# A change to a kernel

A Trainium2 kernel in Tile. Each change is traced through the code before it is run; then its result is given, and at the end why.

## The inputs

From the reference program:

~~~python
D_MODEL = 1024
BATCH = 1
SEQ = 2048
DEPTH = 1
DEC_BATCH = 8
DEC_SEQ = 16
PAST_LEN = 1024
CHUNK = 64
D_MIX = D_MODEL
D_POOL = D_MIX // 4
D_GMLP = (D_MIX - D_POOL) // 2
D_CONV = D_MIX - D_POOL - D_GMLP
POOL_WINDOWS = (2, 4, 8, 16)
N_POOL_GROUPS = len(POOL_WINDOWS)
POOL_GROUP = D_POOL // N_POOL_GROUPS
POOL_CTX = max(POOL_WINDOWS) - 1
GMLP_CHUNK = 128
GMLP_HEADS = 4
GMLP_HEAD_DIM = D_GMLP // GMLP_HEADS
CONV_WIDTH = 31
CONV_CTX = CONV_WIDTH - 1
COL_SIZES = (D_POOL, D_POOL, D_GMLP, D_GMLP, D_GMLP, D_CONV, D_CONV, D_CONV)
D_IN = sum(COL_SIZES)
SPLITS = tuple(int(s) for s in np.cumsum(COL_SIZES)[:-1])
ALPHA = (2 * DEPTH) ** 0.25
BETA = (8 * DEPTH) ** -0.25
LN_EPS = 1e-5
kernel_name = 'hybrid_pool_gmlp_conformer_stream_step'
_first_inputs = setup_inputs
_narrow_inputs = setup_inputs
~~~

The reference program's inputs, by name, type and shape:

~~~text
x_prompt: float32 [1, 2048, 1024]
x_sample: float32 [8, 16, 1024]
state_pool: float32 [1, 8, 15, 256]
state_conv: float32 [1, 8, 30, 384]
w_in: float32 [1, 1024, 2816]
pool_w: float32 [1, 4, 64, 64]
pool_scale: float32 [1, 256]
gmlp_ln_g: float32 [1, 384]
gmlp_ln_b: float32 [1, 384]
gmlp_w: float32 [1, 4, 128, 128]
gmlp_b: float32 [1, 4, 128]
conv_w: float32 [1, 31, 384]
conv_b: float32 [1, 384]
conv_ln_g: float32 [1, 384]
conv_ln_b: float32 [1, 384]
conv_pw_w: float32 [1, 384, 384]
conv_pw_b: float32 [1, 384]
w_out: float32 [1, 1024, 1024]
b_out: float32 [1, 1024]
ln_g: float32 [1, 1024]
ln_b: float32 [1, 1024]
~~~

## The kernel

This version passes the check below.

~~~python
import heapq
from contextlib import ExitStack
import concourse.bass as bass
import concourse.tile as tile
from concourse import mybir
from concourse._compat import with_exitstack
from concourse.masks import make_identity
F32 = mybir.dt.float32
F32R = mybir.dt.float32r
AF = mybir.ActivationFunctionType
ALU = mybir.AluOpType
D = 1024
P = 128
KT = D // P
SEQ = 2048
NB, TS = 8, 16
NTILE = SEQ // P + 1
POOLC, CONVC = 15, 30
TAPS = 31
ALPHA = 2.0 ** 0.25
EPS = 1e-5
COL = {"a": 0, "ga": 256, "u": 512, "v": 896, "gb": 1280, "c1": 1664, "c2": 2048, "gc": 2432}
GROUPS = [
    [("c2", 0), ("c1", 0), ("c2", 1)],
    [("c1", 1), ("c2", 2), ("c1", 2)],
    [("ga", 0), ("a", 0)],
    [("ga", 1), ("a", 1)],
    [("v", 0), ("v", 1), ("v", 2)],
    [("gb", 0), ("gb", 1), ("gb", 2)],
    [("u", 0), ("u", 1), ("u", 2)],
    [("gc", 0), ("gc", 1), ("gc", 2)],
]
BLOCKS = [list(range(0, 6)), list(range(6, 12)), list(range(12, 17))]
TMAX = 768
TAILQ = 9
RING, STAGE = 6, 4
START = 6.0
WARM = 10
STEP = 3.9
CST = {}
_n = 0
for _name, _w in [("cb", 3), ("clg", 3), ("clb", 3), ("pwb", 3), ("psc", 2), ("bs", 4), ("bss", 4),
                  ("invw", 2), ("mask", 2), ("cnt", 32), ("cw", 3 * TAPS)]:
    CST[_name] = (_n, _n + _w)
    _n += _w
NCST = _n
def splits(total):
    tiles = total // P
    n = -(-tiles // 3)
    out, t = [], 0
    for i in range(n):
        w = -(-(tiles - t) // (n - i))
        out.append((t * P, w * P))
        t += w
    return out
@with_exitstack
def encoder_kernel(ctx: ExitStack, tc: tile.TileContext, a):
    nc = tc.nc
    PS = bass.MemoryType.PSUM
    const = ctx.enter_context(tc.tile_pool(name="const", bufs=1))
    core = ctx.enter_context(tc.tile_pool(name="core", bufs=1))
    psm = ctx.enter_context(tc.tile_pool(name="psm", bufs=6, space=PS))
    pst = ctx.enter_context(tc.tile_pool(name="pst", bufs=2, space=PS))
    dram = ctx.enter_context(tc.tile_pool(name="dram", bufs=1, space=bass.MemoryType.DRAM))
    ctx.enter_context(tc.manual_schedule())
    class Clock:
        pe = START
        dve = 0.0
        seq = 0
    events, fill = [], []
    def after(us, fn):
        Clock.seq += 1
        heapq.heappush(events, (Clock.pe + us, Clock.seq, fn))
    def run_fill():
        while fill and Clock.dve < Clock.pe:
            fill.pop(0)[1]()
    def drain(tag=None):
        while fill and (tag is None or any(t == tag for t, _ in fill)):
            fill.pop(0)[1]()
    def poll(us):
        Clock.pe += us
        while events and events[0][0] <= Clock.pe:
            heapq.heappop(events)[2]()
        run_fill()
    def flush():
        while events:
            heapq.heappop(events)[2]()
    class Vector:
        def __getattr__(self, name):
            fn = getattr(nc.vector, name)
            def call(*args, **kw):
                size = kw["in_"] if name.startswith("bn") else kw["out"] if "out" in kw else args[0]
                n = 1
                for d in size.shape[1:]:
                    n *= d
                over = 0.13 if name == "scalar_tensor_tensor" else 0.07
                Clock.dve += over + n / (1920 if name == "tensor_scalar" else 960)
                return fn(*args, **kw)
            return call
    vec = Vector()
    warm = const.tile([P, 1], F32, name="warm")
    nc.vector.memset(warm, 0.0)
    nc.scalar.activation(out=warm, in_=warm, func=AF.Silu)
    mhalf = const.tile([P, 1], F32, name="mhalf")
    nc.gpsimd.memset(mhalf, -0.5)
    ring = {}
    def split(hi, lo, src, then=None):
        nc.scalar.copy(hi, src)
        def low():
            vec.tensor_tensor(out=lo, in0=src, in1=hi.bitcast(F32), op=ALU.subtract)
            if then is not None:
                then()
        if ring.get("ready"):
            after(1.0, low)
        else:
            low()
    def stage():
        return core.tile([P, TMAX], F32, tag="stage", bufs=STAGE, name="stage")
    class Piece:
        def __init__(self, key, src, cols):
            self.key, self.n, self.cols = key, src.shape[1], cols
            self.st = stage()[:, :self.n * cols].rearrange("p (k c) -> p k c", k=self.n)
            nc.sync.dma_start(out=self.st, in_=src)
        def split(self, then=None):
            hi = core.tile([P, 2, 384], F32R, tag="whi", bufs=RING, name="whi")
            lo = core.tile([P, 2, 384], F32R, tag="wlo", bufs=RING, name="wlo")
            split(hi[:, :self.n, :self.cols], lo[:, :self.n, :self.cols], self.st, then)
            ring.setdefault(self.key, []).append((hi, lo))
    def wslice(key, k, c0, n):
        hi, lo = ring[key][k // 2]
        return hi[:, k % 2, c0:c0 + n], lo[:, k % 2, c0:c0 + n]
    def mm3(outs, kdim=KT, hook=None):
        for k in range(kdim):
            for ps, lhs, rhs in outs:
                lh, ll = lhs(k)
                rh, rl = rhs(k)
                nc.tensor.matmul(ps, lh, rh, start=(k == 0), stop=False)
                nc.tensor.matmul(ps, lh, rl, start=False, stop=False)
                nc.tensor.matmul(ps, ll, rh, start=False, stop=(k == kdim - 1))
            if hook is not None:
                hook(k)
            poll(sum(3 * (o[0].shape[-1] / 2400 + 0.0025) for o in outs))
        Clock.dve = max(Clock.dve, Clock.pe)
    gofs = []
    o = 0
    for g in GROUPS:
        gofs.append(o)
        o += len(g) * P * KT
    def w_in(key, g):
        w = len(GROUPS[g]) * P
        v = a["w_in"][:, gofs[g]:gofs[g] + KT * w].rearrange("p (k c) -> p k c", k=KT)
        return [lambda k0=k0: Piece(key, v[:, k0:k0 + 2, :], w) for k0 in range(0, KT, 2)]
    xhi = [None] * (KT // 2)
    xlo = [None] * (KT // 2)
    class XRow:
        def __init__(self, b, k):
            self.k, self.T = k, len(BLOCKS[b]) * P
            t0 = BLOCKS[b][0] * P
            self.st = stage()[:, :self.T]
            nc.sync.dma_start(out=self.st, in_=a["xT"][k * P:(k + 1) * P, t0:t0 + self.T])
        def split(self, then=None):
            kp, h = divmod(self.k, 2)
            if h == 0:
                xhi[kp] = core.tile([P, 2, TMAX], F32R, tag=f"xhi{kp}", name=f"xhi{kp}")
                xlo[kp] = core.tile([P, 2, TMAX], F32R, tag=f"xlo{kp}", name=f"xlo{kp}")
            split(xhi[kp][:, h, :self.T], xlo[kp][:, h, :self.T], self.st, then)
    def xslice(k, t0, n):
        return xhi[k // 2][:, k % 2, t0:t0 + n], xlo[k // 2][:, k % 2, t0:t0 + n]
    wz = const.tile([P, 512], mybir.dt.bfloat16, name="wz")
    nc.gpsimd.memset(wz, 0.0)
    wps = pst.tile([P, 512], F32, tag="tr", name="wps")
    for _ in range(WARM):
        nc.tensor.matmul(wps, wz[:, 0:P], wz, start=True, stop=True)
    wg = w_in((0, 0), 0)
    wv = a["w_in"][:, 0:KT * 384].rearrange("p (k c) -> p k c", k=KT)
    w0 = stage().rearrange("p (k c) -> p k c", k=2)
    whi0 = core.tile([P, 2, 384], F32R, tag="whi", bufs=RING, name="whi")
    wlo0 = core.tile([P, 2, 384], F32R, tag="wlo", bufs=RING, name="wlo")
    ring[0, 0] = [(whi0, wlo0)]
    rows = []
    for k in range(2):
        nc.sync.dma_start(out=w0[:, k, :], in_=wv[:, k, :])
        rows.append(XRow(0, k))
    w1 = wg[1]()
    for k in range(2):
        nc.vector.tensor_copy(whi0[:, k, :], w0[:, k, :])
        nc.vector.tensor_tensor(out=wlo0[:, k, :], in0=w0[:, k, :], in1=whi0[:, k, :].bitcast(F32),
                                op=ALU.subtract)
        rows[k].split()
    w1.split()
    for k in range(2, KT, 2):
        rows = [XRow(0, k), XRow(0, k + 1)]
        if k < 6:
            w1 = wg[k // 2 + 1]()
        for r in rows:
            r.split()
        if k < 6:
            w1.split()
    cst = const.tile([P, NCST], F32, name="cst")
    nc.sync.dma_start(out=cst, in_=a["cst"])
    def C(name, j=0, n=1):
        return cst[:, CST[name][0] + j:CST[name][0] + j + n]
    ident = const.tile([P, P], F32, name="ident")
    make_identity(nc, ident)
    cw = const.tile([P, 3 * TAPS], F32, name="cw")
    nc.vector.tensor_scalar_mul(cw, C("cw", 0, 3 * TAPS), 0.5)
    vg = const.tile([P, 384], F32, name="vg")
    vb = const.tile([P, 384], F32, name="vb")
    wst = const.tile([P, 4, P], F32, name="wst_c")
    wss = const.tile([P, 4, P], F32, name="wss_c")
    pw = const.tile([P, 2, P], F32, name="poolw")
    nc.gpsimd.memset(wss, 0.0)
    nc.gpsimd.memset(pw, 0.0)
    def load_v():
        nc.sync.dma_start(out=vg, in_=a["gmlp_ln_g"].partition_broadcast(P))
        nc.sync.dma_start(out=vb, in_=a["gmlp_ln_b"].partition_broadcast(P))
        nc.sync.dma_start(out=wst, in_=a["gw"])
    def load_pool():
        for j in range(2):
            for h in range(2):
                r = slice(h * 64, h * 64 + 64)
                nc.sync.dma_start(out=pw[r, j, r], in_=a["pool_w"][2 * j + h])
    def load_small():
        for i in range(NB):
            r = slice(i * TS, (i + 1) * TS)
            nc.sync.dma_start(out=wss[r, :, r], in_=a["gw"][0:TS, :, 0:TS])
    def keep_lower(w):
        nc.gpsimd.affine_select(out=w, in_=w, compare_op=ALU.is_ge, fill=0.0, base=0,
                                pattern=[[0, 4], [1, P]], channel_multiplier=-1)
    after(12, load_pool)
    after(32, load_v)
    after(45, lambda: keep_lower(wst))
    after(130, load_small)
    after(145, lambda: keep_lower(wss))
    mixd = [dram.tile([P, D], F32, name=f"mix{i}") for i in range(NTILE)]
    halo_a = const.tile([P, 2, POOLC], F32, name="halo_a")
    halo_c = const.tile([P, 3, CONVC], F32, name="halo_c")
    nc.gpsimd.memset(halo_a, 0.0)
    nc.gpsimd.memset(halo_c, 0.0)
    cp = ctx.enter_context(tc.tile_pool(name="convp", bufs=1))
    tmp_cm = tc.tile_pool(name="tmp", bufs=1, reuse_waits="tile")
    tmp = tmp_cm.__enter__()
    exts = cp.tile([P, 3, NB, CONVC + TS], F32, name="cexts")
    aexts = tmp.tile([P, 2, NB, POOLC + TS], F32, name="aexts")
    def load_states():
        for j in range(3):
            nc.sync.dma_start(out=exts[:, j, :, 0:CONVC], in_=a["state_conv"][j * P:(j + 1) * P])
        for j in range(2):
            nc.sync.dma_start(out=aexts[:, j, :, 0:POOLC], in_=a["state_pool"][j * P:(j + 1) * P])
    def double_states():
        nc.gpsimd.tensor_scalar(exts[:, :, :, 0:CONVC], exts[:, :, :, 0:CONVC], 2.0, 0.0,
                                op0=ALU.mult, op1=ALU.add)
    after(240, load_states)
    after(255, double_states)
    def stats(src, npiece, nm, then):
        st = const.tile([P, npiece, 6], F32, tag=f"st{npiece}", bufs=4, name=nm + "st")
        for i in range(npiece):
            vec.bn_stats(out=st[:, i, :], in_=src(i))
        mv = const.tile([P, 2], F32, tag="mv", bufs=4, name=nm + "mv")
        vec.bn_aggr(out=mv, in_=st.rearrange("p a b -> p (a b)"))
        def rest():
            r = rstd(mv, nm)
            after(1.2, lambda: then(*r))
        after(1.0, rest)
    def rstd(mv, nm):
        rs = const.tile([P, 1], F32, tag="rs", bufs=4, name=nm + "rs")
        nc.gpsimd.tensor_scalar(rs, mv[:, 1:2], 1.0, EPS, op0=ALU.mult, op1=ALU.add)
        nc.gpsimd.tensor_tensor(out=rs, in0=rs, in1=mhalf, op=ALU.pow)
        nm_ = const.tile([P, 1], F32, tag="nm", bufs=4, name=nm + "nm")
        nc.gpsimd.tensor_scalar(nm_, mv[:, 0:1], rs, -1.0, op0=ALU.mult, op1=ALU.mult)
        return rs, nm_
    def normalise(out, src, rs, nm_):
        nc.scalar.activation(out=out, in_=src, func=AF.Identity, scale=rs, bias=nm_)
    pwhi = const.tile([P, 3, 384], F32R, name="pwhi")
    pwlo = const.tile([P, 3, 384], F32R, name="pwlo")
    def load_pw():
        st = [stage()[:, :384] for _ in range(3)]
        for k in range(3):
            nc.sync.dma_start(out=st[k], in_=a["conv_pw_w"][k * P:(k + 1) * P, :])
        for k in range(3):
            split(pwhi[:, k, :], pwlo[:, k, :], st[k])
    conv_state = {}
    def prompt_width(b):
        return min(len(BLOCKS[b]), SEQ // P - BLOCKS[b][0]) * P
    def c_in(b, todo, wkey, hook=None):
        T, Tp = len(BLOCKS[b]) * P, prompt_width(b)
        runs, pss = [], {}
        for what, j, c0 in todo:
            if what == "c2":
                drain(j)
                ext = cp.tile([P, CONVC + TMAX], F32, tag=f"cext{j}", name=f"cext{j}")
                conv_state[(b, "ext", j)] = ext
                nc.gpsimd.tensor_copy(ext[:, 0:CONVC], halo_c[:, j, :])
            for t0, n in splits(T):
                ps = psm.tile([P, 512], F32, tag="mm", name="ps_c")
                pss[(what, j, t0)] = ps
                runs.append((ps[:, :n], lambda k, c0=c0: wslice(wkey, k, c0, P),
                             lambda k, t0=t0, n=n: xslice(k, t0, n)))
        if len(todo) > 1:
            mm3(runs)
        for what, j, c0 in todo:
            ext = conv_state[(b, "ext", j)]
            for t0, n in splits(T):
                if len(todo) == 1:
                    mm3([runs.pop(0)], hook=hook if t0 > 0 else None)
                ps = pss[(what, j, t0)]
                m = max(min(n, Tp - t0), 0)
                pieces = []
                if m > 0:
                    pieces.append((ext[:, CONVC + t0:CONVC + t0 + m], ps[:, :m]))
                if m < n:
                    pieces.append((exts[:, j, :, CONVC:], ps[:, m:n].rearrange("p (b t) -> p b t", b=NB)))
                for e, p in pieces:
                    if what == "c2":
                        nc.scalar.activation(out=e, in_=p, func=AF.Tanh, scale=0.5)
                    else:
                        vec.scalar_tensor_tensor(out=e, in0=e, scalar=1.0, in1=p,
                                                       op0=ALU.add, op1=ALU.mult)
            if what == "c1":
                nc.gpsimd.tensor_copy(halo_c[:, j, :], ext[:, Tp:Tp + CONVC])
                if conv_state.get("held") is None:
                    conv(b, j)
                else:
                    conv_state["held"].append(lambda j=j: conv(b, j))
    def conv(b, j):
        T, Tp = len(BLOCKS[b]) * P, prompt_width(b)
        ext = conv_state[(b, "ext", j)]
        acc = cp.tile([P, TMAX], F32, tag=f"acc{j}", name=f"acc{j}")
        conv_state[(b, "acc", j)] = acc
        parts = [(acc[:, 0:Tp], lambda k: ext[:, k:k + Tp])]
        if T > Tp:
            parts.append((acc[:, Tp:T].rearrange("p (b t) -> p b t", b=NB),
                          lambda k: exts[:, j, :, k:k + TS]))
        def tap(k, out, src):
            w = cw[:, j * TAPS + k:j * TAPS + k + 1]
            if k == 0:
                vec.tensor_scalar(out, src(k), w, C("cb", j), op0=ALU.mult, op1=ALU.add)
            else:
                vec.scalar_tensor_tensor(out=out, in0=src(k), scalar=w, in1=out, op0=ALU.mult, op1=ALU.add)
        for k in range(TAPS):
            for out, src in parts:
                fill.append((j, lambda k=k, out=out, src=src: tap(k, out, src)))
        if T > Tp:
            def states():
                ns = cp.tile([P, 1 + NB, CONVC], F32, tag="ncs", name="ncs")
                nc.scalar.mul(ns[:, 0, :], ext[:, Tp:Tp + CONVC], 0.5)
                nc.scalar.mul(ns[:, 1:, :], exts[:, j, :, TS:TS + CONVC], 0.5)
                nc.sync.dma_start(out=a["o_conv_p"][j * P:(j + 1) * P], in_=ns[:, 0, :])
                nc.sync.dma_start(out=a["o_conv_s"][j * P:(j + 1) * P], in_=ns[:, 1:, :])
            after(4, states)
    def c_gate(b, todo, wkey, hook=None):
        T = len(BLOCKS[b]) * P
        runs = []
        for j, c0 in todo:
            if j == 0:
                conv_state[(b, "sg")] = cp.tile([P, 3, TMAX], F32, tag="sgc", name="sgc")
            for t0, n in splits(T):
                ps = psm.tile([P, 512], F32, tag="mm", name="ps_gc")
                runs.append((ps[:, :n], lambda k, c0=c0: wslice(wkey, k, c0, P),
                             lambda k, t0=t0, n=n: xslice(k, t0, n)))
        if len(todo) > 1:
            mm3(runs, hook=hook)
        sg = conv_state[(b, "sg")]
        for j, c0 in todo:
            for t0, n in splits(T):
                r = runs.pop(0)
                if len(todo) == 1:
                    mm3([r], hook=hook if t0 > 0 else None)
                nc.scalar.activation(out=sg[:, j, t0:t0 + n], in_=r[0], func=AF.Silu)
    def tail_steps(b):
        st = {}
        def there(t0, i):
            tp = pst.tile([P, 384], F32, tag="tr", name="tp_c")
            for j in range(3):
                nc.tensor.transpose(tp[:, j * P:(j + 1) * P],
                                    conv_state[(b, "acc", j)][:, t0 + i * P:t0 + (i + 1) * P], ident)
            z = cp.tile([P, 384], F32, tag="zc", bufs=6, name="zc")
            after(0.4, lambda: stats(lambda _: tp, 1, "c", lambda rs, nm_: normalise(z, tp, rs, nm_)))
            st["z", t0, i] = z
        def back(t0, n, j):
            tb = pst.tile([P, 384], F32, tag="tr", name="tb_c")
            for i in range(n // P):
                nc.tensor.transpose(tb[:, i * P:(i + 1) * P], st["z", t0, i][:, j * P:(j + 1) * P], ident)
            s = cp.tile([P, 384], F32, tag="s", name="s")
            hi = cp.tile([P, 384], F32R, tag=f"shi{j}", name="shi")
            lo = cp.tile([P, 384], F32R, tag=f"slo{j}", name="slo")
            def gate():
                nc.scalar.activation(out=s[:, :n], in_=tb[:, :n], func=AF.Silu,
                                     scale=C("clg", j), bias=C("clb", j))
                split(hi[:, :n], lo[:, :n], s[:, :n])
            after(0.4, gate)
            st["s", t0, j] = (hi, lo)
        def pointwise(t0, n, j):
            nt = n // P
            if j == 0:
                st["m", t0] = cp.tile([P, 3, 3, P], F32, tag="mixs", bufs=1, name="mixs")
            m = st["m", t0]
            sg = conv_state[(b, "sg")]
            ps = psm.tile([P, 512], F32, tag="mm", name="ps_pw")
            mm3([(ps[:, :n], lambda k: (pwhi[:, k, j * P:(j + 1) * P], pwlo[:, k, j * P:(j + 1) * P]),
                  lambda k: (st["s", t0, k][0][:, :n], st["s", t0, k][1][:, :n]))], 3)
            vec.scalar_tensor_tensor(
                out=m[:, :nt, j, :], scalar=C("pwb", j), op0=ALU.add, op1=ALU.mult,
                in0=ps[:, :n].rearrange("p (i t) -> p i t", t=P),
                in1=sg[:, j, t0:t0 + n].rearrange("p (i t) -> p i t", t=P))
            if j == 2:
                for i in range(nt):
                    after(2, lambda i=i: nc.sync.dma_start(out=mixd[BLOCKS[b][t0 // P + i]][:, 5 * P:8 * P],
                                                           in_=m[:, i].rearrange("p j t -> p (j t)")))
        todo = splits(len(BLOCKS[b]) * P)
        for t0, n in todo:
            for i in range(n // P):
                yield lambda: there(t0, i)
        held, conv_state["held"] = conv_state["held"], None
        for fn in held:
            fn()
        for t0, n in todo:
            yield None
            for j in range(3):
                yield lambda: back(t0, n, j)
            yield None
            for j in range(3):
                yield lambda: pointwise(t0, n, j)
    def spread(steps):
        def go():
            try:
                fn = next(steps)
            except StopIteration:
                return
            if fn is not None:
                fn()
            after(STEP, go)
        go()
    b_state = {}
    def b_v(b, wkey, hook=None):
        tiles = BLOCKS[b]
        zb = tmp.tile([P, TMAX // P, 384], F32, tag="wide", name="zb")
        b_state[b] = zb
        i = 0
        while i < len(tiles):
            run = [q for q in tiles[i:i + 3] if q < NTILE - 1] or [tiles[i]]
            sample = run[0] == NTILE - 1
            vn = tmp.tile([P, 3, 384], F32, tag="vn", bufs=2, name="vn")
            for r, q in enumerate(run):
                ps = psm.tile([P, 512], F32, tag="mm", name="ps_v")
                t0 = (i + r) * P
                mm3([(ps[:, :384], lambda k: xslice(k, t0, P), lambda k: wslice(wkey, k, 0, 384))],
                    hook=hook if i + r == len(tiles) - 1 else None)
                def norm(rs, nm_, o=vn[:, r, :], ps=ps):
                    normalise(o, ps[:, :384], rs, nm_)
                    def gain():
                        nc.gpsimd.tensor_tensor(out=o, in0=o, in1=vg, op=ALU.mult)
                        nc.gpsimd.tensor_tensor(out=o, in0=o, in1=vb, op=ALU.add)
                    after(0.8, gain)
                stats(lambda _: ps[:, :384], 1, "v", norm)
            if sample:
                after(7, lambda vn=vn: nc.sync.dma_start(out=a["o_v"], in_=vn[:, 0, :]))
            def mix(hs, i=i, n=len(run), vn=vn, sample=sample):
                for h in hs:
                    ps = psm.tile([P, 512], F32, tag="mm", name="ps_z")
                    pv = ps[:, :n * 96].rearrange("p (r c) -> p r c", c=96)
                    nc.tensor.matmul(pv, (wss if sample else wst)[:, h, :], vn[:, :n, h * 96:(h + 1) * 96],
                                     start=True, stop=True)
                    nc.scalar.activation(out=zb[:, i:i + n, h * 96:(h + 1) * 96], in_=pv, func=AF.Identity,
                                         bias=C("bss" if sample else "bs", h), scale=1.0)
            after(10, lambda mix=mix: mix((0, 1)))
            after(11.5, lambda mix=mix: mix((2, 3)))
            i += len(run)
    def b_gate(b, wkey, hook=None):
        zb = b_state[b]
        for i in range(len(BLOCKS[b])):
            ps = psm.tile([P, 512], F32, tag="mm", name="ps_gb")
            mm3([(ps[:, :384], lambda k: xslice(k, i * P, P), lambda k: wslice(wkey, k, 0, 384))],
                hook=hook if i == len(BLOCKS[b]) - 1 else None)
            sg = tmp.tile([P, 384], F32, tag="sg", bufs=4, name="sgb")
            nc.scalar.activation(out=sg, in_=ps[:, :384], func=AF.Silu)
            after(11, lambda i=i, sg=sg: nc.gpsimd.tensor_tensor(out=zb[:, i, :], in0=zb[:, i, :], in1=sg,
                                                                op=ALU.mult))
    def b_u(b, wkey, hook=None):
        zb = b_state[b]
        for i, q in enumerate(BLOCKS[b]):
            ps = psm.tile([P, 512], F32, tag="mm", name="ps_u")
            mm3([(ps[:, :384], lambda k: xslice(k, i * P, P), lambda k: wslice(wkey, k, 0, 384))],
                hook=hook if i == len(BLOCKS[b]) - 1 else None)
            def out(ps=ps, i=i, q=q):
                yb = tmp.tile([P, 384], F32, tag="yb", bufs=2, name="yb")
                vec.tensor_tensor(out=yb, in0=ps[:, :384], in1=zb[:, i, :], op=ALU.mult)
                def turn():
                    tp = pst.tile([P, 384], F32, tag="tr", name="tp_b")
                    for j in range(3):
                        nc.tensor.transpose(tp[:, j * P:(j + 1) * P], yb[:, j * P:(j + 1) * P], ident)
                    st = tmp.tile([P, 384], F32, tag="yt", bufs=2, name="yt")
                    after(0.4, lambda: nc.scalar.copy(st, tp))
                    after(2.4, lambda: nc.sync.dma_start(out=mixd[q][:, 2 * P:5 * P], in_=st))
                after(3, turn)
            if i < 3:
                after(4, out)
            else:
                out()
    a_state = {}
    def a_gate(b, j, wkey, c0, hook=None):
        T = len(BLOCKS[b]) * P
        sg = tmp.tile([P, TMAX], F32, tag="sga", bufs=2, name="sga")
        a_state[j] = sg
        for t0, n in splits(T):
            ps = psm.tile([P, 512], F32, tag="mm", name="ps_ga")
            mm3([(ps[:, :n], lambda k: wslice(wkey, k, c0, P), lambda k: xslice(k, t0, n))],
                hook=hook if t0 > 0 else None)
            nc.scalar.activation(out=sg[:, t0:t0 + n], in_=ps[:, :n], func=AF.Silu)
    def a_main(b, j, wkey, c0, hook=None):
        T, Tp = len(BLOCKS[b]) * P, prompt_width(b)
        ext = tmp.tile([P, 1152], F32, tag="vn", bufs=2, name="aext")[:, :POOLC + TMAX]
        nc.gpsimd.tensor_copy(ext[:, 0:POOLC], halo_a[:, j, :])
        for t0, n in splits(T):
            ps = psm.tile([P, 512], F32, tag="mm", name="ps_a")
            mm3([(ps[:, :n], lambda k: wslice(wkey, k, c0, P), lambda k: xslice(k, t0, n))],
                hook=hook if t0 > 0 else None)
            m = max(min(n, Tp - t0), 0)
            if m > 0:
                nc.scalar.copy(ext[:, POOLC + t0:POOLC + t0 + m], ps[:, :m])
            if m < n:
                nc.scalar.copy(aexts[:, j, :, POOLC:], ps[:, m:n].rearrange("p (b t) -> p b t", b=NB))
        nc.gpsimd.tensor_copy(halo_a[:, j, :], ext[:, Tp:Tp + POOLC])
        d = tmp.tile([P, 1152], F32, tag="vn", bufs=2, name="dpool")
        def windows(x, s1, s2, out, L, first):
            cur, w, bufs_ = x, 1, [s1, s2]
            for step in range(1 if j == 0 else 3):
                lo = 2 * w - 1
                dst = bufs_[step % 2]
                vec.tensor_tensor(out=dst(lo, L), in0=cur(lo, L), in1=cur(lo - w, L - w), op=ALU.add)
                cur, w = dst, 2 * w
            dst = s2 if cur is s1 else s1
            vec.scalar_tensor_tensor(out=dst(POOLC, L), in0=cur(POOLC - w, L - w), scalar=C("mask", j),
                                           in1=cur(POOLC, L), op0=ALU.mult, op1=ALU.add)
            if first:
                vec.tensor_tensor(out=dst(POOLC, POOLC + 16), in0=dst(POOLC, POOLC + 16),
                                        in1=C("cnt", 16 * j, 16), op=ALU.mult)
            vec.scalar_tensor_tensor(out=out, in0=dst(POOLC, L), scalar=C("invw", j), in1=x(POOLC, L),
                                           op0=ALU.mult, op1=ALU.subtract)
        wide = tmp.tile([P, TMAX // P, 384], F32, tag="wide", name="s12").rearrange("p a b -> p (a b)")
        s1, s2 = wide[:, 0:POOLC + TMAX], wide[:, POOLC + TMAX:2 * (POOLC + TMAX)]
        windows(lambda p, q: ext[:, p:q], lambda p, q: s1[:, p:q], lambda p, q: s2[:, p:q],
                d[:, 0:Tp], POOLC + Tp, b == 0)
        if T > Tp:
            r1 = tmp.tile([P, NB, POOLC + TS], F32, tag="r1", name="r1")
            r2 = tmp.tile([P, NB, POOLC + TS], F32, tag="r2", name="r2")
            windows(lambda p, q: aexts[:, j, :, p:q], lambda p, q: r1[:, :, p:q], lambda p, q: r2[:, :, p:q],
                    d[:, Tp:T].rearrange("p (b t) -> p b t", b=NB), POOLC + TS, False)
            def states():
                nc.sync.dma_start(out=a["o_pool_p"][j * P:(j + 1) * P], in_=ext[:, Tp:Tp + POOLC])
                nc.sync.dma_start(out=a["o_pool_s"][j * P:(j + 1) * P], in_=aexts[:, j, :, TS:TS + POOLC])
            after(4, states)
        sg = a_state[j]
        def mix(t0, n):
            ps = psm.tile([P, 512], F32, tag="mm", name="ps_pool")
            nc.tensor.matmul(ps[:, :n], pw[:, j, :], d[:, t0:t0 + n], start=True, stop=True)
            st = tmp.tile([P, 384], F32, tag="ya", bufs=2, name="ya")
            vec.scalar_tensor_tensor(out=st[:, :n], in0=ps[:, :n], scalar=C("psc", j),
                                           in1=sg[:, t0:t0 + n], op0=ALU.mult, op1=ALU.mult)
            for i in range(n // P):
                after(2, lambda i=i: nc.sync.dma_start(out=mixd[BLOCKS[b][t0 // P + i]][:, j * P:(j + 1) * P],
                                                       in_=st[:, i * P:(i + 1) * P]))
        for i, (t0, n) in enumerate(splits(T)):
            after(9 + 2 * i, lambda t0=t0, n=n: mix(t0, n))
    class Loader:
        def __init__(self, jobs):
            self.jobs, self.out, self.used = list(jobs), [], 0
            self.start()
        def start(self):
            while self.jobs and self.used + self.jobs[0][1] <= STAGE:
                fn, w = self.jobs.pop(0)
                self.used += w
                self.out.append((fn(), w))
        def next(self, n=1):
            for _ in range(n):
                if self.out:
                    job, w = self.out.pop(0)
                    job.split(lambda w=w: self.free(w))
        def free(self, w):
            self.used -= w
            self.start()
        def hook(self, plan):
            return lambda k: self.next(plan.get(k, 0))
    LASTB, LASTG = len(BLOCKS) - 1, len(GROUPS) - 1
    def group_work(b, g, hook):
        key, group = (b, g), GROUPS[g]
        what = group[0][0]
        if what in ("v", "gb", "u"):
            {"v": b_v, "gb": b_gate, "u": b_u}[what](b, key, hook)
        elif what in ("c1", "c2"):
            todo = [(w, j, c * P) for c, (w, j) in enumerate(group)]
            if g == 0:
                c_in(b, todo[:2], key)
                todo = todo[2:]
            for i, t in enumerate(todo):
                c_in(b, [t], key, hook if i == len(todo) - 1 else None)
        elif g == LASTG:
            c_gate(b, [(0, 0)], key)
            c_gate(b, [(1, P), (2, 2 * P)], key, hook)
        else:
            for c, (what, j) in enumerate(group):
                {"ga": a_gate, "a": a_main}[what](b, j, key, c * P, hook if c == len(group) - 1 else None)
    ring["ready"] = True
    after(60, load_pw)
    for b in range(len(BLOCKS)):
        if b > 0:
            drain()
            conv_state["held"] = []
            spread(tail_steps(b - 1))
        for g in range(LASTG):
            loads = Loader([(fn, 1) for fn in w_in((b, g + 1), g + 1)])
            after(6, loads.next)
            after(9, loads.next)
            group_work(b, g, loads.hook({1: 1, 3: 1}))
        if b < LASTB:
            W = [(fn, 1) for fn in w_in((b + 1, 0), 0)]
            X = [(lambda k=k: XRow(b + 1, k), 1) for k in range(KT)]
            loads = Loader(W[:2] + X[:1] + W[2:3] + X[1:3] + W[3:] + X[3:])
            group_work(b, LASTG, loads.hook({1: 1, 2: 1, 3: 2, 4: 2, 5: 2, 6: 2, 7: 1}))
            loads.next(2)
            X = None
    flush()
    tmp_cm.__exit__(None, None, None)
    op = ctx.enter_context(tc.tile_pool(name="outp", bufs=1, reuse_waits="tile"))
    ahead = {}
    class Mixed:
        def __init__(self, q):
            self.q = q
            self.st = [(c0, n, stage()[:, :n]) for c0, n in ((0, TMAX), (TMAX, D - TMAX))]
            for c0, n, st in self.st:
                nc.sync.dma_start(out=st, in_=mixd[q][:, c0:c0 + n])
        def split(self, then=None):
            mhi = op.tile([P, KT, P], F32R, tag="mhi", bufs=3, name="mhi")
            mlo = op.tile([P, KT, P], F32R, tag="mlo", bufs=3, name="mlo")
            for c0, n, st in self.st:
                split(mhi.rearrange("p k t -> p (k t)")[:, c0:c0 + n],
                      mlo.rearrange("p k t -> p (k t)")[:, c0:c0 + n], st, then if c0 > 0 else None)
            ahead[self.q] = (mhi, mlo)
    wv = a["w_out"].rearrange("(k p) c -> p k c", p=P)
    wo = []
    class WRow:
        def __init__(self, k):
            self.k, self.st = k, stage()
            nc.sync.dma_start(out=self.st, in_=wv[:, k, 0:TMAX])
        def split(self, then=None):
            kp, h = divmod(self.k, 2)
            if h == 0:
                wo.append((core.tile([P, 2, TMAX], F32R, tag=f"xhi{kp}", name=f"wohi{kp}"),
                           core.tile([P, 2, TMAX], F32R, tag=f"xlo{kp}", name=f"wolo{kp}")))
            split(wo[kp][0][:, h, :], wo[kp][1][:, h, :], self.st, then)
    jobs = [(lambda q=q: Mixed(q), 2) for q in range(3)]
    for kp in range(KT // 2):
        jobs += [(lambda k=k: WRow(k), 1) for k in (2 * kp, 2 * kp + 1)]
        jobs.append((lambda kp=kp: Piece("wo", wv[:, 2 * kp:2 * kp + 2, TMAX:D], D - TMAX), 1))
    loads = Loader(jobs)
    group_work(LASTB, LASTG, loads.hook({1: 2, 2: 1, 3: 2, 4: 1, 5: 2, 6: 1}))
    while loads.out:
        loads.next()
        flush()
    bc = {}
    for nm in ("b_out", "ln_g", "ln_b"):
        bc[nm] = op.tile([P, D], F32, name=nm)
        nc.sync.dma_start(out=bc[nm], in_=a[nm].partition_broadcast(P))
    nc.gpsimd.tensor_scalar(bc["b_out"], bc["b_out"], 1.0 / ALPHA, 0.0, op0=ALU.mult, op1=ALU.add)
    def wout(k, c0, n):
        if c0 >= TMAX:
            return wslice("wo", k, c0 - TMAX, n)
        hi, lo = wo[k // 2]
        return hi[:, k % 2, c0:c0 + n], lo[:, k % 2, c0:c0 + n]
    NS = ((0, 384), (384, 384), (768, 256))
    resid = {}
    last = const.tile([P, KT, 6], F32, name="last")
    def load_resid(q):
        xr = op.tile([P, D], F32, tag="xr", bufs=3, name="xr")
        nc.sync.dma_start(out=xr, in_=a["x_prompt"][q * P:(q + 1) * P, :] if q < NTILE - 1 else a["x_sample"])
        resid[q] = xr
    def add_bias(q):
        nc.gpsimd.tensor_tensor(out=resid[q], in0=resid[q], in1=bc["b_out"], op=ALU.add)
    def out_runs(q):
        mhi, mlo = ahead.pop(q)
        runs = []
        for c0, n in NS:
            ps = psm.tile([P, 512], F32, tag="mm", name="ps_o")
            runs.append((ps[:, :n], lambda k: (mhi[:, k, :], mlo[:, k, :]), lambda k, c0=c0, n=n: wout(k, c0, n)))
        return runs
    def out_finish(q, runs, together):
        y = resid[q]
        for (c0, n), r in zip(NS, runs):
            if not together:
                mm3([r])
            vec.scalar_tensor_tensor(out=y[:, c0:c0 + n], in0=y[:, c0:c0 + n], scalar=ALPHA,
                                     in1=r[0], op0=ALU.mult, op1=ALU.add)
            if q == NTILE - 1:
                for i in range(c0 // P, (c0 + n) // P):
                    vec.bn_stats(out=last[:, i, :], in_=y[:, i * P:(i + 1) * P])
        dst = a["o_y"][q * P:(q + 1) * P, :] if q < NTILE - 1 else a["o_ys"]
        if q < NTILE - 1:
            def norm(rs, nm_):
                normalise(y, y, rs, nm_)
                after(1.2, gain)
            def gain():
                vec.tensor_tensor(out=y, in0=y, in1=bc["ln_g"], op=ALU.mult)
                vec.tensor_tensor(out=y, in0=y, in1=bc["ln_b"], op=ALU.add)
                after(2.5, lambda: nc.sync.dma_start(out=dst, in_=y))
            after(0.2, lambda: stats(lambda i: y[:, i * 512:(i + 1) * 512], 2, "o", norm))
        else:
            mv = const.tile([P, 2], F32, name="lmv")
            vec.bn_aggr(out=mv, in_=last.rearrange("p a b -> p (a b)"))
            rs, nm_ = rstd(mv, "l")
            c2 = slice(768, D)
            normalise(y[:, c2], y[:, c2], rs, nm_)
            nc.gpsimd.tensor_tensor(out=y[:, c2], in0=y[:, c2], in1=bc["ln_g"][:, c2], op=ALU.mult)
            nc.gpsimd.tensor_tensor(out=y[:, c2], in0=y[:, c2], in1=bc["ln_b"][:, c2], op=ALU.add)
            for c in (slice(0, 384), slice(384, 768)):
                vec.scalar_tensor_tensor(out=y[:, c], in0=y[:, c], scalar=mv[:, 0:1], in1=bc["ln_g"][:, c],
                                         op0=ALU.subtract, op1=ALU.mult)
                vec.scalar_tensor_tensor(out=y[:, c], in0=y[:, c], scalar=rs, in1=bc["ln_b"][:, c],
                                         op0=ALU.mult, op1=ALU.add)
                nc.sync.dma_start(out=dst[:, c], in_=y[:, c])
            nc.sync.dma_start(out=dst[:, c2], in_=y[:, c2])
    for q in range(3):
        load_resid(q)
    for q in range(2):
        add_bias(q)
    both = [out_runs(q) for q in range(2)]
    mm3([r for t in both for r in t])
    for q in range(2):
        out_finish(q, both[q], True)
    tail = tail_steps(LASTB)
    nxt = Mixed(3)
    for q in range(2, NTILE):
        if tail is not None and (not fill or q == TAILQ):
            drain()
            conv_state["held"] = []
            spread(tail)
            tail = None
        if q + 1 < NTILE:
            after(3, nxt.split)
            nxt = Mixed(q + 2) if q + 2 < NTILE else None
            after(8, lambda q=q: load_resid(q + 1))
        after(1.5, lambda q=q: add_bias(q))
        out_finish(q, out_runs(q), False)
    flush()
_OUTS = {
    "o_y": (SEQ, D), "o_ys": (P, D), "o_pool_p": (256, POOLC), "o_conv_p": (384, CONVC),
    "o_pool_s": (256, NB, POOLC), "o_conv_s": (384, NB, CONVC), "o_v": (P, 384),
}
def kernel(**inputs):
    import numpy as np
    import concourse.bacc as bacc
    from concourse.bass_utils import run_bass_kernel_spmd
    x = {k: np.asarray(v) for k, v in inputs.items()}
    f32 = np.float32
    xs = x["x_sample"].reshape(P, D)
    win = x["w_in"][0]
    parts = []
    for g in GROUPS:
        cols = np.concatenate([win[:, COL[n] + j * P:COL[n] + (j + 1) * P] for n, j in g], axis=1)
        parts.append(cols.reshape(KT, P, -1).transpose(1, 0, 2).reshape(P, -1))
    cst = np.zeros((P, NCST), f32)
    def put(name, arr):
        cst[:, CST[name][0]:CST[name][1]] = arr
    for name, key, n in (("cb", "conv_b", 3), ("clg", "conv_ln_g", 3), ("clb", "conv_ln_b", 3),
                         ("pwb", "conv_pw_b", 3), ("psc", "pool_scale", 2)):
        put(name, x[key][0].reshape(n, P).T)
    put("bs", x["gmlp_b"][0].T)
    put("bss", np.concatenate([x["gmlp_b"][0][:, :TS].T] * NB, axis=0))
    put("cw", x["conv_w"][0].T.reshape(3, P, TAPS).transpose(1, 0, 2).reshape(P, 3 * TAPS))
    win_of = [[2, 4], [8, 16]]
    for j in range(2):
        for h in range(2):
            r, w = slice(64 * h, 64 * h + 64), win_of[j][h]
            cst[r, CST["invw"][0] + j] = 1.0 / w
            cst[r, CST["mask"][0] + j] = float(h)
            for t in range(16):
                cst[r, CST["cnt"][0] + 16 * j + t] = w / min(w, t + 1)
    arrays = {
        "xT": np.concatenate([x["x_prompt"][0].T, xs.T], axis=1),
        "x_prompt": x["x_prompt"][0], "x_sample": xs,
        "w_in": np.concatenate(parts, axis=1), "w_out": x["w_out"][0],
        "cst": cst, "gw": x["gmlp_w"][0].transpose(2, 0, 1), "pool_w": x["pool_w"][0],
        "conv_pw_w": x["conv_pw_w"][0],
        "state_pool": x["state_pool"][0].transpose(2, 0, 1),
        "state_conv": x["state_conv"][0].transpose(2, 0, 1),
        "gmlp_ln_g": x["gmlp_ln_g"][0], "gmlp_ln_b": x["gmlp_ln_b"][0],
        "b_out": x["b_out"][0], "ln_g": x["ln_g"][0], "ln_b": x["ln_b"][0],
    }
    arrays = {f"in_{k}": np.ascontiguousarray(v) for k, v in arrays.items()}
    nc = bacc.Bacc("TRN2", target_bir_lowering=False, num_devices=1, dynamic_dma_scratch_size=1024)
    aps = {}
    for k, v in arrays.items():
        aps[k[3:]] = nc.dram_tensor(k, v.shape, mybir.dt.from_np(v.dtype), kind="ExternalInput").ap()
    for k, s in _OUTS.items():
        aps[k] = nc.dram_tensor(k, s, F32, kind="ExternalOutput").ap()
    with tile.TileContext(nc) as tc:
        encoder_kernel(tc, aps)
    got = run_bass_kernel_spmd(nc, [arrays], core_ids=[0]).results[0]
    return (
        got["o_y"].reshape(1, SEQ, D),
        got["o_ys"].reshape(NB, TS, D),
        np.ascontiguousarray(got["o_pool_p"].T).reshape(1, 1, POOLC, 256),
        np.ascontiguousarray(got["o_conv_p"].T).reshape(1, 1, CONVC, 384),
        np.ascontiguousarray(got["o_pool_s"].transpose(1, 2, 0))[None],
        np.ascontiguousarray(got["o_conv_s"].transpose(1, 2, 0))[None],
        got["o_v"].reshape(1, NB, TS, 384),
    )
~~~

## The check

Each version is built for the chip and then run in the instruction-level simulator with its race detector on. The run must end, and the outputs must be finite and agree with the reference within bounds. A version can fail by a data race, a semaphore race, a deadlock, NaN or inf, wrong values, a read of memory that it has not written, or a refusal by the build. The simulator fills memory that was never written with NaN and refuses most reads of bytes that still belong to an earlier tile. Tile gives a tile its slot at its first write; tiles of one tag take their slots in the order in which the code first writes them, while other ready work may be reordered; a deadlock over slots is found when the kernel is built.

## Change 1, to the kernel above

~~~diff
--- before.py
+++ after.py
@@ -204,11 +204,14 @@
     make_identity(nc, ident)
     cw = const.tile([P, 3 * TAPS], F32, name="cw")
     nc.vector.tensor_scalar_mul(cw, C("cw", 0, 3 * TAPS), 0.5)
-    vg = const.tile([P, 384], F32, name="vg")
-    vb = const.tile([P, 384], F32, name="vb")
-    wst = const.tile([P, 4, P], F32, name="wst_c")
-    wss = const.tile([P, 4, P], F32, name="wss_c")
-    pw = const.tile([P, 2, P], F32, name="poolw")
+    cp = ctx.enter_context(tc.tile_pool(name="convp", bufs=1))
+    tmp_cm = tc.tile_pool(name="tmp", bufs=1, reuse_waits="tile")
+    tmp = tmp_cm.__enter__()
+    vg = tmp.tile([P, 384], F32, name="vg")
+    vb = tmp.tile([P, 384], F32, name="vb")
+    wst = tmp.tile([P, 4, P], F32, name="wst_c")
+    wss = tmp.tile([P, 4, P], F32, name="wss_c")
+    pw = tmp.tile([P, 2, P], F32, name="poolw")
     nc.gpsimd.memset(wss, 0.0)
     nc.gpsimd.memset(pw, 0.0)
     def load_v():
@@ -237,9 +240,6 @@
     halo_c = const.tile([P, 3, CONVC], F32, name="halo_c")
     nc.gpsimd.memset(halo_a, 0.0)
     nc.gpsimd.memset(halo_c, 0.0)
-    cp = ctx.enter_context(tc.tile_pool(name="convp", bufs=1))
-    tmp_cm = tc.tile_pool(name="tmp", bufs=1, reuse_waits="tile")
-    tmp = tmp_cm.__enter__()
     exts = cp.tile([P, 3, NB, CONVC + TS], F32, name="cexts")
     aexts = tmp.tile([P, 2, NB, POOLC + TS], F32, name="aexts")
     def load_states():
@@ -342,7 +342,8 @@
                 fill.append((j, lambda k=k, out=out, src=src: tap(k, out, src)))
         if T > Tp:
             def states():
-                ns = cp.tile([P, 1 + NB, CONVC], F32, tag="ncs", name="ncs")
+                ns = cp.tile([P, 384], F32, tag="s", name="ncs")[:, :(1 + NB) * CONVC]
+                ns = ns.rearrange("p (i t) -> p i t", t=CONVC)
                 nc.scalar.mul(ns[:, 0, :], ext[:, Tp:Tp + CONVC], 0.5)
                 nc.scalar.mul(ns[:, 1:, :], exts[:, j, :, TS:TS + CONVC], 0.5)
                 nc.sync.dma_start(out=a["o_conv_p"][j * P:(j + 1) * P], in_=ns[:, 0, :])
@@ -671,7 +672,7 @@
     resid = {}
     last = const.tile([P, KT, 6], F32, name="last")
     def load_resid(q):
-        xr = op.tile([P, D], F32, tag="xr", bufs=3, name="xr")
+        xr = op.tile([P, D], F32, tag="xr", bufs=4, name="xr")
         nc.sync.dma_start(out=xr, in_=a["x_prompt"][q * P:(q + 1) * P, :] if q < NTILE - 1 else a["x_sample"])
         resid[q] = xr
     def add_bias(q):
@@ -718,9 +719,9 @@
                                          op0=ALU.mult, op1=ALU.add)
                 nc.sync.dma_start(out=dst[:, c], in_=y[:, c])
             nc.sync.dma_start(out=dst[:, c2], in_=y[:, c2])
+    for q in range(4):
+        load_resid(q)
     for q in range(3):
-        load_resid(q)
-    for q in range(2):
         add_bias(q)
     both = [out_runs(q) for q in range(2)]
     mm3([r for t in both for r in t])
@@ -732,13 +733,14 @@
         if tail is not None and (not fill or q == TAILQ):
             drain()
             conv_state["held"] = []
-            spread(tail)
+            after(2.5, lambda tail=tail: spread(tail))
             tail = None
         if q + 1 < NTILE:
             after(3, nxt.split)
             nxt = Mixed(q + 2) if q + 2 < NTILE else None
-            after(8, lambda q=q: load_resid(q + 1))
-        after(1.5, lambda q=q: add_bias(q))
+            after(3, lambda q=q: add_bias(q + 1))
+        if 4 <= q + 2 < NTILE:
+            after(7 if q == 2 else 1, lambda q=q: load_resid(q + 2))
         out_finish(q, out_runs(q), False)
     flush()
 _OUTS = {
~~~

### Trace

1. Hunks in order.
 - (a) `cp` and `tmp` open earlier, and `vg`, `vb`, `wst`, `wss`, `pw` move from `const` to `tmp`.
 - (b) The old pool openings go.
 - (c) `ns` leaves tag `ncs` for tag `s` in `cp` (bufs 1), as a view of 270 of 384 columns.
 - (d) `xr` goes from 3 to 4 bufs.
 - (e) The prologue loads residuals 0..3 and biases 0..2.
 - (f) `spread(tail)` is delayed by 2.5. `add_bias(q + 1)` comes at 3. `load_resid(q + 2)` comes at 7 for q=2 and at 1 otherwise.

2. Space, in bytes per partition with each tile rounded to 32.
 - `const` is 13312 without the moved tiles.
 - `core` is 12288+36864+49152 = 98304.
 - `cp` without `ncs` is 57024.
 - `tmp` is 43904+8192 = 52096.
 - `op` is 12288+12288+12288+16384 = 53248.
 - The peak with `op` is 221888. The same sum for the old code is 13312+8192+98304+57024+1088+49152 = 227072. The peak fell, and the `tmp` phase is 220736, so a space refusal is excluded.

3. Do the five moved tiles outlive `tmp`? `vg` and `vb` are read in `gain` of `b_v`, `wst` and `wss` in its `mix`, and `pw` in `a_main`'s `mix`. All of these are events of block 2, group 6 or earlier. `flush()` empties the heap, including events added during it, before `tmp_cm.__exit__`. What follows in block 2 is `c_gate`, which reads none of them. The memsets still precede `load_pool` (12) and `load_small` (130). The names collide with no tag in `tmp`. `op` tiles landing there wait through the pool's tile tracking. This hunk is sound.

4. `ns` shape: (1+8)*30 = 270, and the rearrange with t=30 gives 9 rows. `ns[:, 0, :]` is [P,30] and `ns[:, 1:, :]` is [P,8,30], both as before. The operands are legal, and every byte that the DMAs read is written by the two `nc.scalar.mul`.

5. Can `ns` fall between the write of an `s` and its late reader `low` (after 1.0), both in one slot? `states` exists only for b=2, while the tail of block 1 runs. Times run from the block start.
 - Group 0 polls 8 times 1.63, then 3.9 and 2.62, ending at 19.56. (c1,1) ends at 26.08.
 - The tail's `go` calls land at 0, 4.89, 9.78, 14.02, 17.92 and 22.00. The seventh, due at 25.90, lands at 26.08. It runs the held `conv(2,0)`, and `conv(2,1)` follows directly.
 - Both `states` are due at 30.08 and run at about 30.31. The first `back` runs at 29.98 or 30.31, and its `gate` is due at least 0.4 later, so it comes after both `ns` tiles.
 - The j=2 `states` is due at 39.12+4 = 43.12. The third `back`'s `low` runs by about 40.6, and the following steps are a None and then `pointwise`.

 No `s` is open at any `ns` write. Each later ACT write waits only for DMAs or reads already issued. That suspicion ends without a fault.

6. Residual indices. The prologue loads 0,1,2,3 and biases 0,1,2. q=2 loads 4 and biases 3. q=3 loads 5 and biases 4. q=9 loads 11 and biases 10. q=14 loads 16 and biases 15. q=15 biases 16 only, and q=16 does neither. Each is loaded and biased once. An iteration lasts 3.9+3.9+2.62 = 10.42, so the bias at 3 and the load at 7 both fall inside it. `resid[q]` exists when `y = resid[q]` reads it, and the dictionary raises no error.

7. Slots of `xr`: tiles 0..3 fill all four. Tile 4, the first reuse, is written by `after(7 if q == 2 else 1, ...)` at q=2. It needs the release of tile 0, whose last access is `nc.sync.dma_start(out=dst, in_=y)` in `gain`. Is that store issued before the load? The nominal chain is 0.2+1.0+1.2+1.2+2.5 = 6.1, below 7. But `after` counts from `Clock.pe` at the poll where the parent fires, so the rounding accumulates.

8. Exact polls at q=2, with P0 the clock after the joint `mm3`. `out_finish(0)` and `out_finish(1)` with `together` True do not poll, and neither does anything before the first `mm3([r])`. The 384-column runs poll 3*(0.16+0.0025) = 0.4875 for each k, 16 polls in all for the first two runs.
 - `stats` is due at 0.2 and runs at poll 1 (0.4875).
 - `rest` is due at 1.4875. Poll 3 is 1.4625, so it runs at poll 4 (1.95).
 - `norm` is due at 3.15 and runs at poll 7 (3.4125).
 - `gain` is due at 4.6125 and runs at poll 10 (4.875).
 - The store is due at 7.375. Poll 15 is 7.3125, so it runs at poll 16 (7.8).
 - `load_resid(4)` is due at 7.0. Poll 14 is 6.825, so it runs at poll 15 (7.3125).

 The load comes one poll before the store. The stores of tiles 0 and 1 both fall at 7.8, so no `xr` slot is free at 7.3125.

9. Could a nested poll shift this? Only `pointwise` calls `mm3` from an event. The tail begins with five `there` steps, at 2.5 at the earliest, so no `pointwise` falls inside q=2. `nxt.split` and `add_bias` move no clock. The old code loaded tile 3 at due time 8, which is poll 17 (8.1275), after the store at 7.8. The new value 7 lost that.

10. Consequence: both DMAs are on `nc.sync`, under `tc.manual_schedule()`. The load of tile 4 sits on SP ahead of the store of tile 0. Its first write waits for a slot that only that store, or the store of tile 1, 2 or 3 behind it, can release. The Trainium skill's "DMA: Bandwidth & Descriptors" puts any semaphore wait on the issuing sequencer before dispatch, so the waiting load holds back the store behind it. That closes a cycle. Tile's allocation by first write meets the same cycle while building. Whether the scheduler could lift the store over the load is not printed, but a manual schedule speaks for code order.

11. Later trips: at q=3, `load_resid(5)` at 1 takes a slot of tiles 0 or 1, whose stores went out in q=2. At q=4, `load_resid(6)` takes tile 2, finished during q=3. At q=14, tile 16 takes tile 12, finished during q=13. Only q=2 is wrong.

12. The delayed `spread(tail)` binds `tail` by default argument. `conv_state["held"] = []` is set before it, and no convolution is queued in this phase, so it is harmless.

13. Weighing: the pool moves, the `s` sharing and the indices hold. The one fault is the `xr` slot for tile 4, requested at 7.3125 while the releasing store is issued at 7.8 on the same queue. The forecast is a slot deadlock found at build. The remaining doubt is whether the builder may reorder the store ahead.

Verdict before the run: it deadlocks (chance of passing: 12 in 100).

### Result

The version deadlocked.

~~~text
DeadlockException: Deadlock detected!
Tile xr_6101 (needed by I-6102, InstDMACopy from kernel.py::676) is waiting for a slot of tag 'xr' (without tag= or offset=, a tile's tag is its name) of pool 'outp' (bufs=4); all of that tag's slots are held by xr_5812, xr_5814, xr_5816, xr_5818.
Tile tb_c_6369 (needed by I-6370, InstMatmult from kernel.py::384) is waiting for a slot of tag 'tr' of pool 'pst' (bufs=2); all of that tag's slots are held by tp_c_6222, tp_c_6269.
If the tiles on a line above must be live at the same time, raise bufs= for their tag or give some of them another tag.
  line 797, in kernel: with tile.TileContext(nc) as tc:
~~~

## Trying a fix

Steps 7 to 10 found it. xr_6101 is tile 4, and xr_5812 to xr_5818 are residuals 0 to 3: its load, due at 7, precedes the stores due at 7.375. The second line follows: `add_bias(4)` then blocks gpsimd, whose `rstd` work must precede the releases of tp_c_6222 and tp_c_6269.

~~~diff
--- before.py
+++ after.py
@@ -741,5 +741,5 @@
             after(3, lambda q=q: add_bias(q + 1))
         if 4 <= q + 2 < NTILE:
-            after(7 if q == 2 else 1, lambda q=q: load_resid(q + 2))
+            after(8 if q == 2 else 1, lambda q=q: load_resid(q + 2))
         out_finish(q, out_runs(q), False)
     flush()
~~~

Due at 8, the load of tile 4 runs at poll 17 (8.1275), after both stores at poll 16 (7.8); the heap also puts 7.375 before 8. It still falls inside the 10.42 of q=2, so `add_bias(4)` finds its residual in q=3. Later loads take slots whose stores were issued one iteration earlier. Space and buffer counts do not change. The risk left is a fault in the pool moves or the shared `s` slot that the build stopped short of showing. Chance of passing: 88 in 100.

The patched version passed the check.

The pass confirms that the load's place in q=2 was the whole fault the check met; the patched version was not run on a chip. The patch cures it: the load now comes after the stores in SP's order, with no wait added. It gives up one unit of the load's lead, about 0.8 as polled. No run tested the pool moves or the shared `s` slot alone.

## Why change 1 failed

The deciding rule comes from the code and the message: when all slots of a tag are held, the next tile's first write must not come, on an in-order queue, ahead of every access that could free one of them. Under `manual_schedule()` the DMAs on `nc.sync` keep code order, so the events' polls fix that order. Before the change there were only three slots, but the first reuse, residual 3, was due at 8 and so came after the stores.

On a chip. The build stops while the instructions are being ordered, so no program exists and nothing reaches a chip.

The trace in hindsight. The forecast was right. Step 8 decided it: it replaced the nominal sum of 6.1 by the real polls and found the load ahead of the stores. Step 10 turned that into the cycle on `nc.sync`. The result settles step 10's doubt: the scheduler did not lift the store over the load. The patched version's pass agrees with step 11, that only the load in q=2 was misplaced, and with the closures of steps 2 to 6 as far as the check goes. The trace did not foresee the second line of the message, the `tr` slots, which went away with the first.

To carry over. When a hand-timed load is moved or its tag's `bufs` changed, work out at which poll the load and the slot-releasing store are really issued. Unless a `flush()` empties the heap first, each link of an `after` chain runs only at the first poll at or past its due time, so a nominal sum of 6.1 became 7.8 here.
